# A change to a kernel

A Trainium2 kernel in Tile. Each change is traced through the code before it is run; then its result is given, and at the end why.

## The reference

~~~python
import jax, jax.numpy as jnp
from jax import lax
import numpy as np
D_MODEL = 2048
BATCH = 1
SEQ = 256
DEPTH = 1
MEM_LEN = 256
MLA_HEADS = 8
Q_LORA = 512
KV_LORA = 512
QK_NOPE = 128
QK_ROPE = 64
V_HEAD = 128
ROPE_THETA = 10000.0
MLA_OUT = MLA_HEADS * V_HEAD
CONV_WIDTH = 1024
CONV_K = 3
X_HEADS = 4
X_HEAD_DIM = 256
X_WIDTH = X_HEADS * X_HEAD_DIM
D_FF = 5632
FFN_CONV_K = 3
N_BRANCH = 3
Q_BLOCK = 128
EPS = 1e-6
SPLITS = (Q_LORA, KV_LORA, QK_ROPE, CONV_WIDTH, CONV_WIDTH, CONV_WIDTH, X_WIDTH, N_BRANCH * D_MODEL)
IN_COLS = Q_LORA + KV_LORA + QK_ROPE + 3 * CONV_WIDTH + X_WIDTH + N_BRANCH * D_MODEL
kernel_name = "hybrid_mla_shortconv_memxattn_convffn_encoder"
def rmsnorm(x, g):
    xf = x.astype(jnp.float32)
    y = xf * lax.rsqrt(jnp.mean(xf * xf, axis=-1, keepdims=True) + EPS)
    return (y * g.astype(jnp.float32)).astype(x.dtype)
def rope_angles(positions):
    inv_freq = jnp.power(ROPE_THETA, -jnp.arange(0, QK_ROPE, 2, dtype=jnp.float32) / QK_ROPE)
    ang = positions.astype(jnp.float32)[..., None] * inv_freq
    return jnp.cos(ang), jnp.sin(ang)
def apply_rope(t, cos, sin):
    tf = t.astype(jnp.float32)
    t1, t2 = jnp.split(tf, 2, axis=-1)
    out = jnp.concatenate([t1 * cos - t2 * sin, t1 * sin + t2 * cos], axis=-1)
    return out.astype(t.dtype)
def dwconv_centred(u, w):
    C = u.shape[-1]
    K = w.shape[0]
    return lax.conv_general_dilated(
        u, w[:, None, :].astype(u.dtype), window_strides=(1,), padding=[(K // 2, K // 2)],
        dimension_numbers=("NWC", "WIO", "NWC"), feature_group_count=C)
def mla_attention(q_nope, q_rope, k_nope, k_rope, v):
    B, S, H, _ = q_nope.shape
    nb = S // Q_BLOCK
    scale = (QK_NOPE + QK_ROPE) ** -0.5
    def blocks(t):
        return jnp.swapaxes(t.reshape((B, nb, Q_BLOCK) + t.shape[2:]), 0, 1)
    def one_block(qs):
        qn, qr = qs
        s = (jnp.einsum("bqhd,bkhd->bhqk", qn, k_nope)
             + jnp.einsum("bqhr,bkr->bhqk", qr, k_rope))
        p = jax.nn.softmax(s.astype(jnp.float32) * scale, axis=-1).astype(v.dtype)
        return jnp.einsum("bhqk,bkhd->bqhd", p, v)
    o = lax.map(one_block, (blocks(q_nope), blocks(q_rope)))
    return jnp.swapaxes(o, 0, 1).reshape(B, S, H * V_HEAD)
def memory_attention(q, mem_n, w_mem_kv):
    B, S, _ = q.shape
    M = mem_n.shape[1]
    kv = (mem_n @ w_mem_kv).reshape(B, M, 2, X_HEADS, X_HEAD_DIM)
    k, v = kv[:, :, 0], kv[:, :, 1]
    qh = q.reshape(B, S, X_HEADS, X_HEAD_DIM)
    s = jnp.einsum("bshd,bmhd->bhsm", qh, k).astype(jnp.float32) * (X_HEAD_DIM ** -0.5)
    p = jax.nn.softmax(s, axis=-1).astype(v.dtype)
    return jnp.einsum("bhsm,bmhd->bshd", p, v).reshape(B, S, X_WIDTH)
def hybrid_layer(x, mem, cos, sin, mix_norm, w_in, q_norm, w_uq, kv_norm, w_ukv, w_o_mla,
                 conv_w, w_out_conv, mem_norm, w_mem_kv, w_o_mem, gate_bias, w_o,
                 ffn_norm, w_up, ffn_conv_w, w_down):
    B, S, D = x.shape
    h = rmsnorm(x, mix_norm)
    z = h @ w_in
    idx = np.cumsum(np.array(SPLITS))[:-1].tolist()
    c_q, c_kv, k_r, cv, cb, cc, q_x, g = jnp.split(z, idx, axis=-1)
    q = (rmsnorm(c_q, q_norm) @ w_uq).reshape(B, S, MLA_HEADS, QK_NOPE + QK_ROPE)
    q_nope, q_rope = q[..., :QK_NOPE], q[..., QK_NOPE:]
    q_rope = apply_rope(q_rope, cos[:, :, None, :], sin[:, :, None, :])
    kv = (rmsnorm(c_kv, kv_norm) @ w_ukv).reshape(B, S, MLA_HEADS, QK_NOPE + V_HEAD)
    k_nope, v = kv[..., :QK_NOPE], kv[..., QK_NOPE:]
    k_rope = apply_rope(k_r, cos, sin)
    y_mla = mla_attention(q_nope, q_rope, k_nope, k_rope, v) @ w_o_mla
    y_conv = (cb * dwconv_centred(cc * cv, conv_w)) @ w_out_conv
    y_mem = memory_attention(q_x, rmsnorm(mem, mem_norm), w_mem_kv) @ w_o_mem
    gates = jax.nn.sigmoid((g + gate_bias).astype(jnp.float32)).astype(x.dtype)
    gates = gates.reshape(B, S, N_BRANCH, D)
    merged = gates[:, :, 0] * y_mla + gates[:, :, 1] * y_conv + gates[:, :, 2] * y_mem
    x = x + merged @ w_o
    u = dwconv_centred(rmsnorm(x, ffn_norm) @ w_up, ffn_conv_w)
    a, b = jnp.split(u, 2, axis=-1)
    x = x + (jax.nn.silu(a) * b) @ w_down
    return x
def setup_inputs(seed: int = 0) -> dict:
    key = jax.random.key(seed)
    ks = jax.random.split(key, 24)
    L = DEPTH
    f32 = jnp.float32
    def nrm(k, shape, scale):
        return jax.random.normal(k, shape, f32) * scale
    def gain(k, shape):
        return 1.0 + 0.01 * jax.random.normal(k, shape, f32)
    return {
        "x": nrm(ks[0], (BATCH, SEQ, D_MODEL), 1.0),
        "mem": nrm(ks[1], (BATCH, MEM_LEN, D_MODEL), 1.0),
        "positions": jnp.broadcast_to(jnp.arange(SEQ, dtype=jnp.int32), (BATCH, SEQ)),
        "mix_norm": gain(ks[2], (L, D_MODEL)),
        "w_in": nrm(ks[3], (L, D_MODEL, IN_COLS), D_MODEL ** -0.5),
        "q_norm": gain(ks[4], (L, Q_LORA)),
        "w_uq": nrm(ks[5], (L, Q_LORA, MLA_HEADS * (QK_NOPE + QK_ROPE)), Q_LORA ** -0.5),
        "kv_norm": gain(ks[6], (L, KV_LORA)),
        "w_ukv": nrm(ks[7], (L, KV_LORA, MLA_HEADS * (QK_NOPE + V_HEAD)), KV_LORA ** -0.5),
        "w_o_mla": nrm(ks[8], (L, MLA_OUT, D_MODEL), MLA_OUT ** -0.5),
        "conv_w": nrm(ks[9], (L, CONV_K, CONV_WIDTH), CONV_K ** -0.5),
        "w_out_conv": nrm(ks[10], (L, CONV_WIDTH, D_MODEL), CONV_WIDTH ** -0.5),
        "mem_norm": gain(ks[11], (L, D_MODEL)),
        "w_mem_kv": nrm(ks[12], (L, D_MODEL, 2 * X_WIDTH), D_MODEL ** -0.5),
        "w_o_mem": nrm(ks[13], (L, X_WIDTH, D_MODEL), X_WIDTH ** -0.5),
        "gate_bias": nrm(ks[14], (L, N_BRANCH * D_MODEL), 0.01),
        "w_o": nrm(ks[15], (L, D_MODEL, D_MODEL), D_MODEL ** -0.5),
        "ffn_norm": gain(ks[16], (L, D_MODEL)),
        "w_up": nrm(ks[17], (L, D_MODEL, 2 * D_FF), D_MODEL ** -0.5),
        "ffn_conv_w": nrm(ks[18], (L, FFN_CONV_K, 2 * D_FF), FFN_CONV_K ** -0.5),
        "w_down": nrm(ks[19], (L, D_FF, D_MODEL), D_FF ** -0.5),
        "final_norm": gain(ks[20], (D_MODEL,)),
    }
def reference(x, mem, positions, mix_norm, w_in, q_norm, w_uq, kv_norm, w_ukv, w_o_mla,
              conv_w, w_out_conv, mem_norm, w_mem_kv, w_o_mem, gate_bias, w_o,
              ffn_norm, w_up, ffn_conv_w, w_down, final_norm):
    cos, sin = rope_angles(positions)
    for l in range(DEPTH):
        x = hybrid_layer(x, mem, cos, sin, mix_norm[l], w_in[l], q_norm[l], w_uq[l], kv_norm[l],
                         w_ukv[l], w_o_mla[l], conv_w[l], w_out_conv[l], mem_norm[l],
                         w_mem_kv[l], w_o_mem[l], gate_bias[l], w_o[l], ffn_norm[l], w_up[l],
                         ffn_conv_w[l], w_down[l])
    return rmsnorm(x, final_norm)
_drawn_inputs = setup_inputs
def setup_inputs(seed=0):
    import zlib
    import numpy as np
    out = dict(_drawn_inputs(seed))
    spreads = {}
    factors = {'mix_norm': 5.858,
     'q_norm': 64.0,
     'kv_norm': 64.0,
     'mem_norm': 64.0,
     'gate_bias': 33.803,
     'ffn_norm': 64.0,
     'final_norm': 32.94}
    for name, (base, spread) in spreads.items():
        noise = np.random.default_rng([zlib.crc32(name.encode()), seed]).standard_normal(out[name].shape)
        drawn = base * np.exp(spread * noise) if base else spread * noise
        out[name] = __import__('jax').numpy.asarray(drawn.astype(out[name].dtype))
    for name, factor in factors.items():
        out[name] = (out[name] * factor).astype(out[name].dtype)
    return out
~~~

## The kernel

This version passes the check below.

~~~python
import math
from contextlib import ExitStack
import numpy as np
import concourse.bass as bass
import concourse.tile as tile
from concourse import mybir
from concourse._compat import with_exitstack
from concourse.masks import make_identity
F32 = mybir.dt.float32
F32R = mybir.dt.float32r
I32 = mybir.dt.int32
AF = mybir.ActivationFunctionType
ALU = mybir.AluOpType
AX = mybir.AxisListType
PSUM = bass.MemoryType.PSUM
P = 128
D = 2048
T = 256
KC = D // P
QL = 512
HEADS = 8
NOPE = 128
ROPE = 64
VD = 128
CW = 1024
XH = 4
XD = 256
FF = 5632
NFF = FF // P
NG = 2
GF = NFF // NG
EPS = 1e-6
WB = 2048
COLS = {}
_n = 0
for _name, _w in (
    ("mix", KC), ("mem", KC), ("qn", 4), ("kvn", 4), ("ffn", KC), ("fin", KC),
    ("gb", 3 * KC), ("cw", 3 * 8), ("invf", 1), ("sign", 1),
):
    COLS[_name] = _n
    _n += _w
NCOLS = _n
def _parts(c, bits, n):
    out = []
    for _ in range(n - 1):
        m, e = math.frexp(c)
        part = math.ldexp(round(math.ldexp(m, bits)), e - bits)
        out.append(part)
        c -= part
    out.append(c)
    return [float(np.float32(x)) for x in out]
TWO_PI = 2.0 * math.pi
WAKE = 8
TAIL = 4
STEP = 4096.0
COARSE = _parts(TWO_PI * STEP, 7, 5)
FINE = _parts(TWO_PI, 11, 4)
MAGIC = 12582912.0
PI_IN = 3.1415925
@with_exitstack
def tile_kernel(ctx: ExitStack, tc: tile.TileContext, a, out):
    nc = tc.nc
    ctx.enter_context(nc.allow_low_precision(reason="float32r halves hold float32 exactly"))
    const = ctx.enter_context(tc.tile_pool(name="const", bufs=1))
    raws = ctx.enter_context(tc.tile_pool(name="raws", bufs=3))
    his = ctx.enter_context(tc.tile_pool(name="his", bufs=3))
    los = ctx.enter_context(tc.tile_pool(name="los", bufs=2))
    slots = ctx.enter_context(tc.tile_pool(name="slots", bufs=54))
    tmp = ctx.enter_context(tc.tile_pool(name="tmp", bufs=2))
    tiny = ctx.enter_context(tc.tile_pool(name="tiny", bufs=2))
    mmps = ctx.enter_context(tc.tile_pool(name="mmps", bufs=5, space=PSUM))
    atps = ctx.enter_context(tc.tile_pool(name="atps", bufs=3, space=PSUM))
    def f32(ap):
        return ap.bitcast(F32)
    def slot(name, dtype=F32):
        return slots.tile([P, 2 * T], dtype, tag="slot", name=name)
    def half(t, i):
        return t[:, i * T : (i + 1) * T]
    def temp(name):
        tag, bufs = {"hl": ("hl", 2), "t": ("t", 3), "s": ("s", 2), "sq": ("sq", 3)}.get(name, ("w", 8))
        return tmp.tile([P, T], F32, tag=tag, name=name, bufs=bufs)
    cols = const.tile([P, NCOLS], F32, name="cols")
    nc.scalar.dma_start(cols, a["cols"])
    taps = const.tile([P, 6 * NFF], F32, name="taps")
    def col(name, i=0):
        if name == "fcw":
            return taps[:, i : i + 1]
        c = COLS[name] + i
        return cols[:, c : c + 1]
    ident = const.tile([P, P], F32, name="ident")
    make_identity(nc, ident)
    ones = const.tile([P, P], F32, name="ones")
    nc.gpsimd.memset(ones, 1.0)
    mhalf = const.tile([P, 2], F32, name="mhalf")
    nc.gpsimd.memset(mhalf, -0.5)
    def load(src, n=WB, pieces=1):
        raw = raws.tile([P, WB], F32, tag="raw", name="raw")
        w = n // pieces
        for i in range(pieces):
            s = slice(i * w, (i + 1) * w)
            nc.sync.dma_start(raw[:, s], src[:, s])
            yield raw
    def halves(raw, n=WB, pieces=1):
        hi = his.tile([P, WB], F32R, tag="hi", name="hi")
        lo = los.tile([P, WB], F32R, tag="lo", name="lo")
        w = n // pieces
        for i in range(pieces):
            s = slice(i * w, (i + 1) * w)
            nc.scalar.activation(hi[:, s], raw[:, s], AF.Copy)
            nc.vector.tensor_tensor(lo[:, s], raw[:, s], f32(hi[:, s]), op=ALU.subtract)
        return hi, lo
    def block(src, n=WB):
        return halves(next(load(src, n)), n)
    def psum(pool=mmps, tag="mm"):
        return pool.tile([P, 2 * T], F32, tag=tag, name="ps")
    def mm(hi, lo, off, xs):
        ps = psum()
        acc(ps, hi, lo, off, xs, True, True)
        return ps
    def acc(ps, hi, lo, off, xs, first, final):
        n = len(xs)
        for k, x in enumerate(xs):
            s = slice(off + k * P, off + (k + 1) * P)
            start, stop = first and k == 0, final and k == n - 1
            if stop:
                nc.tensor.matmul(ps[:, 0:T], lo[:, s], x[:, 0:T], start=False, stop=False)
                nc.tensor.matmul(ps, hi[:, s], x, start=start, stop=True)
            else:
                nc.tensor.matmul(ps, hi[:, s], x, start=start, stop=False)
                nc.tensor.matmul(ps[:, 0:T], lo[:, s], x[:, 0:T], start=False, stop=False)
    def acc1(ps, hi, lo, off, xs, first, final):
        p1 = ps[:, 0:T]
        n = len(xs)
        for k, x in enumerate(xs):
            s = slice(off + k * P, off + (k + 1) * P)
            start, stop = first and k == 0, final and k == n - 1
            nc.tensor.matmul(p1, hi[:, s], x[:, 0:T], start=start, stop=False)
            nc.tensor.matmul(p1, lo[:, s], x[:, 0:T], start=False, stop=False)
            nc.tensor.matmul(p1, hi[:, s], x[:, T:], start=False, stop=stop)
    def mm1(hi, lo, off, xs):
        ps = psum()
        acc1(ps, hi, lo, off, xs, True, True)
        return ps[:, 0:T]
    def total(ps):
        hl = temp("hl")
        nc.scalar.activation(hl, ps[:, T:], AF.Copy)
        t = temp("t")
        nc.vector.tensor_tensor(t, ps[:, 0:T], hl, op=ALU.add)
        return t
    def split(dst, src, gain=None):
        w = dst.shape[1] // 2
        if gain is None:
            nc.scalar.activation(dst[:, 0:w], src, AF.Copy)
            nc.vector.tensor_tensor(dst[:, w:], src, f32(dst[:, 0:w]), op=ALU.subtract)
        else:
            nc.scalar.activation(dst[:, 0:w], src, AF.Copy, scale=gain)
            nc.vector.scalar_tensor_tensor(
                dst[:, w:], src, gain, f32(dst[:, 0:w]), op0=ALU.mult, op1=ALU.subtract
            )
    def scaled(p1, by, name, gain=None):
        t = temp("t")
        nc.vector.tensor_tensor(t, p1, by, op=ALU.mult)
        d = slot(name, F32R)
        split(d, t, gain)
        return d
    def square_sum(sq, t, first):
        if first:
            nc.scalar.activation(sq, t, AF.Square)
        else:
            s = temp("s")
            nc.scalar.activation(s, t, AF.Square)
            nc.vector.tensor_tensor(sq, sq, s, op=ALU.add)
    def feature_sums(sq):
        ps = atps.tile([P, 2 * T], F32, tag="at", name="psm")
        for h in range(2):
            nc.tensor.matmul(
                ps[:, h : h + 1], sq[:, h * P : (h + 1) * P], ones[:, 0:1], start=True, stop=True
            )
        return ps[:, 0:2]
    def rsqrt(e, name):
        r = const.tile([P, 2], F32, name=name + "r")
        nc.gpsimd.tensor_tensor(r, e, mhalf, op=ALU.pow)
        return r
    def norm_factor(sq, n, name):
        e = tiny.tile([P, 2], F32, tag=name + "e", name=name + "e")
        nc.vector.tensor_scalar(e, feature_sums(sq), 1.0 / n, EPS, op0=ALU.mult, op1=ALU.add)
        return rsqrt(e, name)
    def spread(r, dst=None):
        ps = atps.tile([P, 2 * T], F32, tag="at", name="pss")
        for h in range(2):
            dg = tmp.tile([P, P], F32, tag="dg", name="dg")
            nc.vector.tensor_scalar(dg, ident, r[:, h : h + 1], None, op0=ALU.mult)
            nc.tensor.matmul(ps[:, h * P : (h + 1) * P], ones, dg, start=True, stop=True)
        if dst is None:
            return ps[:, 0:T]
        nc.scalar.activation(dst, ps[:, 0:T], AF.Copy)
        return dst
    class Tokens:
        def __init__(self, src, gain, name):
            self.src, self.gain, self.name = src, gain, name
            self.raw, self.xs, self.sq = [], [], temp("sq")
        def load(self, n):
            i = len(self.raw)
            t = self.raw[-1][0] if i % 2 else slots.tile([P, 2 * T], F32, tag="raw", name="xr", bufs=4)
            o = (i % 2) * T
            nc.sync.dma_start(t[:, o : o + n * T], self.src[:, i * T : (i + n) * T])
            self.raw += [(t, (i + j) % 2) for j in range(n)]
        def split(self, i):
            d = slot(f"{self.name}{i}", F32R)
            split(d, half(*self.raw[i]), col(self.gain, i))
            self.xs.append(d)
    def square(tok, k):
        square_sum(tok.sq, half(*tok.raw[k]), k == 0)
    win = iter(range(a["win"].shape[0]))
    def wblock():
        return block(a["win"][next(win)])
    wake = psum(atps, "at")
    for i in range(WAKE):
        nc.tensor.matmul(wake[:, 0:P], ones, ident, start=True, stop=True)
    tok = Tokens(a["xT"], "mix", "h")
    xs = tok.xs
    wl = [load(a["wkv"][b], pieces=4) for b in range(3)]
    for i in range(4):
        tok.load(1)
        raw = next(wl[0])
        wl[0] = wl[0] if i < 3 else raw
    for b in range(1, 3):
        for i in range(4):
            if i % 2 == 0:
                tok.load(2)
            raw = next(wl[b])
        wl[b] = raw
    for i in range(2):
        tok.load(2)
    first = [psum(atps, "at") for _ in range(2)] + [psum() for _ in range(2)]
    for b in range(4):
        raw = wl[b] if b < 3 else next(load(a["wkv"][b]))
        hi, lo = halves(raw, pieces=4)
        for k in range(4 * b, 4 * b + 4):
            tok.split(k)
            for i in range(4):
                acc1(first[i], hi, lo, (4 * (k % 4) + i) * P, [xs[k]], k == 0, k == KC - 1)
            square(tok, k)
    nc.scalar.dma_start(taps, a["taps"])
    def latent(p1, z, sq, gain, i):
        split(z, p1, col(gain, i))
        square_sum(sq, p1, i == 0)
    mem = Tokens(a["memT"], "mem", "m")
    ms = mem.xs
    zkv = [slot(f"zkv{i}", F32R) for i in range(4)]
    zq = [slot(f"zq{i}", F32R) for i in range(4)]
    kvsq, qsq = temp("sq"), temp("sq")
    for i in range(4):
        latent(first[i][:, 0:T], zkv[i], kvsq, "kvn", i)
    for i in range(4):
        latent(mm1(*wblock(), 0, xs), zq[i], qsq, "qn", i)
        if i == 0:
            rs = norm_factor(tok.sq, D, "x")
            rsb = spread(rs, const.tile([P, T], F32, name="rsb"))
            rs2 = const.tile([P, 2], F32, name="rs2")
            nc.vector.tensor_tensor(rs2, rs, rs, op=ALU.mult)
            rs2b = const.tile([P, T], F32, name="rs2b")
            nc.vector.tensor_tensor(rs2b, rsb, rsb, op=ALU.mult)
        for _ in range(2):
            mem.load(2)
        for k in range(4 * i, 4 * i + 4):
            mem.split(k)
            square(mem, k)
    def latent_factor(sq, name, scale):
        e = tiny.tile([P, 2], F32, tag=name + "e", name=name + "e")
        nc.vector.scalar_tensor_tensor(
            e, feature_sums(sq), 1.0 / QL, rs2, op0=ALU.mult, op1=ALU.mult
        )
        nc.vector.tensor_scalar(e, e, EPS, None, op0=ALU.add)
        f = const.tile([P, 2], F32, name=name + "f")
        nc.vector.scalar_tensor_tensor(f, rsqrt(e, name), scale, rs, op0=ALU.mult, op1=ALU.mult)
        return f
    kx = []
    pend = []
    mb = slot("mb")
    for i in range(8):
        pend.append(mm1(*block(a["wmk"][i]), 0, ms))
        if i == 1:
            spread(norm_factor(mem.sq, D, "m"), half(mb, 0))
        if i >= 1:
            for ps in pend:
                kx.append(scaled(ps, half(mb, 0), f"kx{len(kx)}"))
            pend = []
    def values(src, n, nblk, xs, name):
        ps = [psum() for _ in range(2)]
        for b in range(nblk):
            hi, lo = block(src[n * nblk + b])
            for k in range(4):
                x = xs[b * 4 + k]
                s = slice(k * 512, (k + 1) * 512)
                start, stop = b + k == 0, b == nblk - 1 and k == 3
                for h in range(2):
                    xh = x[:, h * P : (h + 1) * P]
                    xl = x[:, T + h * P : T + (h + 1) * P]
                    nc.tensor.matmul(ps[h], xh, hi[:, s], start=start, stop=False)
                    nc.tensor.matmul(ps[h], xh, lo[:, s], start=False, stop=False)
                    nc.tensor.matmul(ps[h], xl, hi[:, s], start=False, stop=stop)
        vs = []
        for h in range(2):
            vh, vl = slot(f"{name}h{n}{h}", F32R), slot(f"{name}l{n}{h}", F32R)
            nc.scalar.activation(vh, ps[h], AF.Copy)
            nc.vector.tensor_tensor(vl, ps[h], f32(vh), op=ALU.subtract)
            vs.append((vh, vl))
        return vs
    vx = []
    fb = const.tile([P, 2 * T], F32, name="fb")
    for n in range(2):
        vx.append(values(a["wmv"], n, 4, ms, "vx"))
        f = latent_factor(*((kvsq, "kv", 1.0), (qsq, "q", (NOPE + ROPE) ** -0.5))[n])
        spread(f, half(fb, n))
    pos = half(slot("pos", I32), 0)
    nc.scalar.dma_start(pos, a["pos"])
    ang = temp("ang")
    nc.vector.tensor_copy(ang, pos)
    nc.vector.tensor_scalar(ang, ang, col("invf"), None, op0=ALU.mult)
    for unit, parts in ((TWO_PI * STEP, COARSE), (TWO_PI, FINE)):
        n = temp("n")
        nc.vector.tensor_scalar(n, ang, 1.0 / unit, MAGIC, op0=ALU.mult, op1=ALU.add)
        nc.vector.tensor_scalar(n, n, MAGIC, None, op0=ALU.subtract)
        for c in parts:
            nc.vector.scalar_tensor_tensor(ang, n, -c, ang, op0=ALU.mult, op1=ALU.add)
    nc.vector.tensor_scalar(ang, ang, PI_IN, -PI_IN, op0=ALU.min, op1=ALU.max)
    rot = slot("rot")
    cos, sin = half(rot, 0), half(rot, 1)
    neg = temp("neg")
    nc.vector.tensor_scalar(neg, ang, -1.0, None, op0=ALU.mult)
    nc.vector.tensor_tensor(neg, neg, ang, op=ALU.max)
    nc.vector.tensor_scalar(neg, neg, -1.0, math.pi / 2, op0=ALU.mult, op1=ALU.add)
    nc.scalar.activation(sin, ang, AF.Sin)
    nc.scalar.activation(cos, neg, AF.Sin)
    nc.vector.tensor_scalar(sin, sin, col("sign"), None, op0=ALU.mult)
    def rope(x, w):
        sw = slot("sw")
        for q in range(4):
            o = q ^ 1
            nc.scalar.dma_start(
                sw[q * 32 : (q + 1) * 32, 0 : w * T], x[o * 32 : (o + 1) * 32, 0 : w * T]
            )
        for i in range(w):
            nc.vector.tensor_tensor(half(x, i), half(x, i), cos, op=ALU.mult)
            nc.vector.tensor_tensor(half(sw, i), half(sw, i), sin, op=ALU.mult)
            nc.vector.tensor_tensor(half(x, i), half(x, i), half(sw, i), op=ALU.add)
    def products(q, k):
        return [(q[:, 0:T], k[:, 0:T]), (q[:, T:], k[:, 0:T]), (q[:, 0:T], k[:, T:])]
    def attend(terms, row, vslices, name, res):
        ps = atps.tile([P, 2 * T], F32, tag="at", name="pss")
        for h in range(2):
            for i, (q, k) in enumerate(terms):
                nc.tensor.matmul(
                    half(ps, h), q[:, h * P : (h + 1) * P], k, start=i == 0, stop=i == len(terms) - 1
                )
        nm = tiny.tile([P, 2], F32, tag="nm", name="nm")
        nc.vector.tensor_reduce(
            nm, ps.rearrange("p (h k) -> p h k", h=2), axis=AX.X, op=ALU.max, negate=True
        )
        sm = tiny.tile([P, 2], F32, tag="sm", name="sm")
        p = slot("p")
        for h in range(2):
            nc.scalar.activation(
                half(p, h), half(ps, h), AF.Exp, bias=nm[:, h : h + 1], accum_out=sm[:, h : h + 1]
            )
        rc = tiny.tile([P, 2], F32, tag="rc", name="rc")
        nc.vector.reciprocal(rc, sm)
        for h in range(2):
            nc.vector.scalar_tensor_tensor(
                half(p, h), half(p, h), rc[:, h : h + 1], row, op0=ALU.mult, op1=ALU.mult
            )
        yield
        pst = atps.tile([P, 2 * T], F32, tag="at", name="pst")
        for c in range(2):
            for h in range(2):
                o = c * T + h * P
                nc.tensor.transpose(
                    pst[:, o : o + P], p[:, h * T + c * P : h * T + (c + 1) * P], ident
                )
        ph, pl = slot("ph", F32R), slot("pl", F32R)
        nc.scalar.activation(ph, pst, AF.Copy)
        nc.vector.tensor_tensor(pl, pst, f32(ph), op=ALU.subtract)
        yield
        for j, v in enumerate(vslices):
            po = atps.tile([P, 2 * T], F32, tag="at", name="po")
            for c, (vh, vl) in enumerate(v):
                nc.tensor.matmul(po[:, 0:T], vh, half(ph, c), start=c == 0, stop=False)
                nc.tensor.matmul(po[:, 0:T], vl, half(ph, c), start=False, stop=False)
                nc.tensor.matmul(po[:, 0:T], vh, half(pl, c), start=False, stop=c == 1)
            o = slot(f"{name}{j}", F32R)
            split(o, po[:, 0:T])
            res.append(o)
    oa, om = [], []
    kn, qn, qr, vn = {}, {}, {}, {}
    def latent_head(h):
        r = slice(64 * (h % 2), 64 * (h % 2) + 64)
        e = half(qr[h // 2], h % 2)
        c = slice((h % 4) * P, (h % 4 + 1) * P)
        return attend(
            products(qn[h], kn[h]) + [(e, krs[:, 0:T]), (e[r], krs[r, T:])], half(fb, 0),
            [[(vh[:, c], vl[:, c]) for vh, vl in vn[h // 4]]], f"oa{h}_", oa,
        )
    def memory_head(h):
        vsl = []
        for j in range(2):
            c = slice((h % 2) * T + j * P, (h % 2) * T + (j + 1) * P)
            vsl.append([(vh[:, c], vl[:, c]) for vh, vl in vx[h // 2]])
        return attend(
            products(qx[2 * h], kx[2 * h]) + products(qx[2 * h + 1], kx[2 * h + 1]), half(mb, 0),
            vsl, f"om{h}_", om,
        )
    flying = []
    def advance(start=None):
        for g in list(flying):
            if next(g, 0) == 0:
                flying.remove(g)
        if start is not None:
            next(start)
            flying.append(start)
    raw = next(load(a["wkr"], KC * ROPE))
    wk = his.tile([P, WB], F32R, tag="hi", name="wk")
    wk4 = wk.rearrange("p (k h c) -> p k h c", k=KC, h=2)
    raw3 = raw[:, 0 : KC * ROPE].rearrange("p (k c) -> p k c", k=KC)
    nc.scalar.activation(wk4[:, :, 0, :], raw3, AF.Copy)
    nc.vector.tensor_tensor(wk4[:, :, 1, :], raw3, f32(wk4[:, :, 0, :]), op=ALU.subtract)
    ps = psum()
    for k, x in enumerate(xs):
        nc.tensor.matmul(ps, wk[:, k * P : (k + 1) * P], x, start=k == 0, stop=k == KC - 1)
    both = total(ps)
    qx = []
    for i in range(8):
        qx.append(scaled(mm1(*wblock(), 0, xs), rsb, f"qx{i}", XD**-0.5))
        if i == 0:
            fold = tmp.tile([P, P], F32, tag="dg", name="fold")
            for h in range(2):
                nc.vector.tensor_tensor(
                    fold[:, 64 * h : 64 * h + 64], ident[:, 0:64], ident[:, 64:], op=ALU.add
                )
            ps = atps.tile([P, 2 * T], F32, tag="at", name="psk")
            nc.tensor.matmul(ps[:, 0:T], fold, both, start=True, stop=True)
            kr = slot("kr")
            nc.vector.tensor_tensor(half(kr, 0), ps[:, 0:T], rsb, op=ALU.mult)
            rope(kr, 1)
            krs = slot("krs", F32R)
            split(krs, half(kr, 0))
        advance(memory_head(i // 2) if i % 2 == 1 else None)
    def conv(x, dst, w, wi, wn):
        nc.scalar.activation(dst, x, AF.Copy, scale=col(w, wn + wi))
        nc.vector.scalar_tensor_tensor(
            dst[:, 1:T], x[:, 0 : T - 1], col(w, wi), dst[:, 1:T], op0=ALU.mult, op1=ALU.add
        )
        nc.vector.scalar_tensor_tensor(
            dst[:, 0 : T - 1], x[:, 1:T], col(w, 2 * wn + wi), dst[:, 0 : T - 1],
            op0=ALU.mult, op1=ALU.add,
        )
    yc = []
    def gated_conv():
        for i in range(8):
            v = temp("cv")
            nc.scalar.activation(v, mm1(*wblock(), 0, xs), AF.Copy)
            yield
            nc.vector.tensor_tensor(v, mm1(*wblock(), 0, xs), v, op=ALU.mult)
            nc.vector.tensor_tensor(v, v, rs2b, op=ALU.mult)
            u = temp("u")
            conv(v, u, "cw", i, 8)
            yield
            t = temp("t")
            nc.vector.tensor_tensor(t, mm1(*wblock(), 0, xs), rsb, op=ALU.mult)
            nc.vector.tensor_tensor(u, u, t, op=ALU.mult)
            y = slot(f"yc{i}", F32R)
            split(y, u)
            yc.append(y)
            yield
    def keys(b):
        hi, lo = block(a["wuk"][b])
        for i in range(4):
            kn[4 * b + i] = scaled(mm1(hi, lo, i * 4 * P, zkv), half(fb, 0), f"kn{4 * b + i}")
    def queries(b):
        hi, lo = block(a["wuq"][b])
        for i in range(4):
            qn[4 * b + i] = scaled(mm1(hi, lo, i * 4 * P, zq), half(fb, 1), f"qn{4 * b + i}")
    def rotary_queries():
        hi, lo = block(a["wuq"][2])
        for i in range(2):
            q = slot("qr")
            for j in range(2):
                p1 = mm1(hi, lo, (2 * i + j) * 4 * P, zq)
                nc.vector.tensor_tensor(half(q, j), p1, half(fb, 1), op=ALU.mult)
            rope(q, 2)
            lows = slot("ql", F32R)
            for j in range(2):
                d = slot(f"qr{2 * i + j}", F32R)
                for e in range(2):
                    r, o = (slice(64 * n, 64 * n + 64) for n in (e, 1 - e))
                    x, low = half(q, j)[r], half(lows, j)[r]
                    nc.scalar.activation(half(d, e)[r], x, AF.Copy)
                    nc.vector.tensor_tensor(low, x, f32(half(d, e)[r]), op=ALU.subtract)
                    nc.gpsimd.dma_start(half(d, e)[o], low)
                qr[2 * i + j] = d
    gc = gated_conv()
    next(gc)
    advance()
    todo = [rotary_queries, lambda: keys(0), lambda: vn.update({0: values(a["wuv"], 0, 1, zkv, "vn")}),
            lambda: queries(0), 0, 1, 2, 3, lambda: keys(1),
            lambda: vn.update({1: values(a["wuv"], 1, 1, zkv, "vn")}), lambda: queries(1),
            4, None, 5, None, 6, None, 7, None, None]
    for job in todo:
        next(gc, None)
        if callable(job):
            job()
            advance()
        else:
            advance(None if job is None else latent_head(job))
    for _ in gc:
        pass
    mg = [slot(f"mg{i}", F32R) for i in range(KC)]
    for pair in range(KC // 2):
        ms_ = [None, None]
        for br, (w, src) in enumerate((("woa", oa), ("woc", yc), ("wom", om))):
            gs = []
            for j in range(2):
                hi, lo = wblock()
                t = total(mm(hi, lo, 0, xs))
                nc.vector.tensor_tensor(t, t, rsb, op=ALU.mult)
                g = temp(f"g{j}")
                nc.scalar.activation(g, t, AF.Sigmoid, bias=col("gb", br * KC + 2 * pair + j))
                gs.append(g)
            hi, lo = block(a[w][pair])
            for j in range(2):
                t = total(mm(hi, lo, j * 8 * P, src))
                if br == 0:
                    ms_[j] = temp(f"mg{j}")
                    nc.vector.tensor_tensor(ms_[j], t, gs[j], op=ALU.mult)
                else:
                    nc.vector.tensor_tensor(t, t, gs[j], op=ALU.mult)
                    nc.vector.tensor_tensor(ms_[j], ms_[j], t, op=ALU.add)
        for j in range(2):
            split(mg[2 * pair + j], ms_[j])
    x2 = [slot(f"xr{i}") for i in range(KC // 2)]
    h2 = []
    fsq = temp("sq")
    for i in range(KC):
        if i % 2 == 0:
            nc.sync.dma_start(x2[i // 2], a["xT"][:, i * T : (i + 2) * T])
        hi, lo = block(a["wo"][i])
        t = total(mm(hi, lo, 0, mg))
        x = half(x2[i // 2], i % 2)
        nc.vector.tensor_tensor(x, x, t, op=ALU.add)
        d = slot(f"h2_{i}", F32R)
        split(d, x, col("ffn", i))
        h2.append(d)
        square_sum(fsq, x, i == 0)
    rfb = []
    def up(c):
        ps = [mm(*block(a["wup"][2 * c + part]), 0, h2) for part in range(2)]
        if not rfb:
            rfb.append(spread(norm_factor(fsq, D, "f"), half(fb, 0)))
        ab = []
        for part in range(2):
            t = total(ps[part])
            u = temp(f"u{part}")
            nc.vector.tensor_tensor(u, t, rfb[0], op=ALU.mult)
            v = temp(f"v{part}")
            conv(u, v, "fcw", part * NFF + c, 2 * NFF)
            ab.append(v)
        s = temp("si")
        nc.scalar.activation(s, ab[0], AF.Silu)
        nc.vector.tensor_tensor(s, s, ab[1], op=ALU.mult)
        f = slot(f"f{c}", F32R)
        split(f, s)
        return f
    osq = temp("sq")
    wdn = iter(range(a["wdn"].shape[0]))
    def down(fs, tiles, last):
        n = len(fs) // 2
        for i in range(tiles):
            ps = psum()
            for b in range(2):
                hi, lo = block(a["wdn"][next(wdn)], n=n * P)
                acc(ps, hi, lo, 0, fs[b * n : (b + 1) * n], b == 0, b == 1)
            x = half(x2[i // 2], i % 2)
            nc.vector.tensor_tensor(x, x, total(ps), op=ALU.add)
            if last:
                square_sum(osq, x, i == 0)
                nc.scalar.activation(x, x, AF.Copy, scale=col("fin", i))
    ready = []
    for g in range(NG):
        fs = ready + [up(c) for c in range(g * GF + len(ready), (g + 1) * GF)]
        ready = [up((g + 1) * GF)] if g < NG - 1 else []
        last = g == NG - 1
        down(fs, KC - TAIL if last else KC, last)
    gains = slot("gains")
    nc.scalar.dma_start(gains, a["fing"])
    rows = []
    for h in range(2):
        pt = atps.tile([P, 2 * T], F32, tag="at", name="ptr")
        for c in range(TAIL):
            src = half(x2[(KC - TAIL + c) // 2], c % 2)
            nc.tensor.transpose(pt[:, c * P : (c + 1) * P], src[:, h * P : (h + 1) * P], ident)
        rows.append(slot(f"rows{h}"))
        nc.scalar.activation(rows[h], pt, AF.Copy)
    rest = tiny.tile([P, 2], F32, tag="rest", name="rest")
    nc.vector.tensor_scalar(rest, feature_sums(osq), 1.0 / D, EPS, op0=ALU.mult, op1=ALU.add)
    po = [psum() for _ in range(2)]
    def part(h, c, hi, lo, k):
        f = fs[c]
        fh, fl = f[:, h * P : (h + 1) * P], f[:, T + h * P : T + (h + 1) * P]
        s = slice(k * 512, (k + 1) * 512)
        nc.tensor.matmul(po[h], fh, hi[:, s], start=c == 0, stop=False)
        nc.tensor.matmul(po[h], fh, lo[:, s], start=False, stop=False)
        nc.tensor.matmul(po[h], fl, hi[:, s], start=False, stop=c == GF - 1)
    def finish(h):
        y, junk = slot(f"y{h}"), slot("junk")
        nc.vector.tensor_tensor(y, po[h], rows[h], op=ALU.add)
        m = tiny.tile([P, 2], F32, tag="om", name="om")
        nc.scalar.activation(junk, y, AF.Square, accum_out=m[:, 0:1])
        nc.vector.tensor_tensor(y, y, gains, op=ALU.mult)
        nc.vector.tensor_scalar(
            m[:, 1:2], m[:, 0:1], 1.0 / D, rest[:, h : h + 1], op0=ALU.mult, op1=ALU.add
        )
        r = tiny.tile([P, 1], F32, tag="or", name="or")
        nc.gpsimd.tensor_tensor(r, m[:, 1:2], mhalf[:, 0:1], op=ALU.pow)
        dg = tmp.tile([P, P], F32, tag="dg", name="dg")
        nc.vector.tensor_scalar(dg, ident, r, None, op0=ALU.mult)
        ps = atps.tile([P, 2 * T], F32, tag="at", name="pso")
        nc.tensor.matmul(ps[:, 0:P], ones, dg, start=True, stop=True)
        nc.scalar.activation(y, y, AF.Copy, scale=r)
        o = (KC - TAIL) * T + h * TAIL * P
        nc.scalar.dma_start(out[:, o : o + TAIL * P], y)
        for i in range((KC - TAIL) // 2):
            x = x2[i].rearrange("p (j t) -> p j t", j=2)[:, :, h * P : (h + 1) * P]
            for j in range(2):
                nc.vector.tensor_tensor(x[:, j], x[:, j], ps[:, 0:P], op=ALU.mult)
            dst = out[:, 2 * i * T : 2 * (i + 1) * T].rearrange("p (j t) -> p j t", j=2)
            nc.sync.dma_start(dst[:, :, h * P : (h + 1) * P], x)
    kept = []
    for b in range(0, GF, 4):
        raw = raws.tile([P, WB], F32, tag="raw", name="raw")
        n = min(4, GF - b)
        for j in range(n // 2):
            nc.sync.dma_start(raw[:, j * 1024 : (j + 1) * 1024], a["wdt"][b // 2 + j])
        hi, lo = halves(raw, n * 512)
        if b + 8 > GF:
            kept += [(b + k, hi, lo, k) for k in range(n)]
            continue
        for k in range(n):
            for h in range(2):
                part(h, b + k, hi, lo, k)
    for h in range(2):
        for args in kept:
            part(h, *args)
        finish(h)
def _rows(w):
    k, n = w.shape
    return w.reshape(k // P, P, n // P, P).transpose(2, 1, 0, 3)
def _blocks(w, per):
    t = _rows(w)
    n, p, kc, c = t.shape
    return t.reshape(n // per, per, p, kc, c).transpose(0, 2, 1, 3, 4).reshape(n // per, p, -1)
def _wide(w, per):
    k, n = w.shape
    t = w.reshape(k // (P * per), per, P, n // 512, 512).transpose(3, 0, 2, 1, 4)
    return t.reshape(-1, P, per * 512)
def _colmajor(v):
    return np.asarray(v).reshape(-1, P).T
def _layout(x, mem, positions, mix_norm, w_in, q_norm, w_uq, kv_norm, w_ukv, w_o_mla, conv_w,
            w_out_conv, mem_norm, w_mem_kv, w_o_mem, gate_bias, w_o, ffn_norm, w_up, ffn_conv_w,
            w_down, final_norm):
    def feature_major(t):
        return t[0].T.reshape(KC, P, T).transpose(1, 0, 2).reshape(P, KC * T)
    o_kr = 2 * QL
    o_c = o_kr + ROPE
    o_qx = o_c + 3 * CW
    o_g = o_qx + XH * XD
    r = np.arange
    order = [r(QL), r(o_qx, o_g)]
    for i in range(8):
        order += [o_c + part * CW + i * P + r(P) for part in (0, 2, 1)]
    for pair in range(KC // 2):
        order += [o_g + br * D + 2 * pair * P + r(2 * P) for br in range(3)]
    h = r(HEADS)[:, None]
    nope = (h * (NOPE + ROPE) + r(NOPE)).ravel()
    rot = (h * (NOPE + ROPE) + NOPE + r(ROPE)).ravel()
    keys = (h * (NOPE + VD) + r(NOPE)).ravel()
    vals = (h * (NOPE + VD) + NOPE + r(VD)).ravel()
    inv_freq = (10000.0 ** (-r(0, ROPE, 2) / ROPE)).astype(np.float32)
    sign = np.where(r(P) % 64 < 32, -1.0, 1.0).astype(np.float32)
    cols = [
        _colmajor(mix_norm[0]), _colmajor(mem_norm[0]), _colmajor(q_norm[0]),
        _colmajor(kv_norm[0]), _colmajor(ffn_norm[0]), _colmajor(final_norm),
        _colmajor(gate_bias[0]), _colmajor(conv_w[0]),
        inv_freq[r(P) % 32][:, None], sign[:, None],
    ]
    per = GF // 2
    dn = w_down[0].reshape(2 * NG, per, P, KC, P).transpose(0, 3, 2, 1, 4)
    dn = dn.reshape(NG, 2, KC, P, per * P).transpose(0, 2, 1, 3, 4)
    dn = dn.reshape(2 * NG * KC, P, per * P)[: 2 * (NG * KC - TAIL)]
    up = _blocks(w_up[0], 1).reshape(2, NFF, P, WB).transpose(1, 0, 2, 3).reshape(2 * NFF, P, WB)
    return {
        "xT": feature_major(x),
        "memT": feature_major(mem),
        "pos": np.broadcast_to(positions[0], (P, T)),
        "cols": np.concatenate(cols, axis=1),
        "taps": _colmajor(ffn_conv_w[0]),
        "wkv": _wide(w_in[0][:, QL : 2 * QL], 4),
        "wkr": w_in[0][:, o_kr:o_c].reshape(KC, P, ROPE).transpose(1, 0, 2).reshape(P, KC * ROPE),
        "win": _blocks(w_in[0][:, np.concatenate(order)], 1),
        "wmk": _blocks(w_mem_kv[0][:, : XH * XD], 1),
        "wmv": _wide(w_mem_kv[0][:, XH * XD :], 4),
        "wuk": _blocks(w_ukv[0][:, keys], 4),
        "wuv": _wide(w_ukv[0][:, vals], 4),
        "wuq": _blocks(w_uq[0][:, np.concatenate([nope, rot])], 4),
        "woa": _blocks(w_o_mla[0], 2),
        "woc": _blocks(w_out_conv[0], 2),
        "wom": _blocks(w_o_mem[0], 2),
        "wo": _blocks(w_o[0], 1),
        "wup": up,
        "wdn": dn,
        "wdt": _wide(w_down[0][(NG - 1) * GF * P :, D - TAIL * P :], 2),
        "fing": np.broadcast_to(final_norm[D - TAIL * P :], (P, TAIL * P)),
    }
def kernel(**inputs):
    import concourse.bacc as _bacc
    from concourse.bass_utils import run_bass_kernel_spmd as _run
    laid = _layout(**{k: np.asarray(v) for k, v in inputs.items()})
    nc = _bacc.Bacc("TRN2", target_bir_lowering=False, num_devices=1)
    arrays, aps = {}, {}
    for name, v in laid.items():
        v = np.ascontiguousarray(v)
        arrays[f"in_{name}"] = v
        aps[name] = nc.dram_tensor(
            f"in_{name}", v.shape, mybir.dt.from_np(v.dtype), kind="ExternalInput"
        ).ap()
    out = nc.dram_tensor("out_0", (P, KC * T), F32, kind="ExternalOutput").ap()
    with tile.TileContext(nc, schedule_with_timeline_sim=True) as tc:
        tile_kernel(tc, aps, out)
    res = _run(nc, [arrays], core_ids=[0]).results[0]["out_0"]
    n = KC - TAIL
    res = np.asarray(res)
    left = res[:, : n * T].reshape(P, n, T).transpose(2, 1, 0).reshape(T, n * P)
    right = res[:, n * T :].reshape(P, 2, TAIL * P).transpose(1, 0, 2).reshape(T, TAIL * P)
    return np.concatenate([left, right], axis=1)[None]
~~~

## The check

Each version is built for the chip and then run in the instruction-level simulator with its race detector on. The run must end, and the outputs must be finite and agree with the reference within bounds. A version can fail by a data race, a semaphore race, a deadlock, NaN or inf, wrong values, a read of memory that it has not written, or a refusal by the build. The simulator fills memory that was never written with NaN and refuses most reads of bytes that still belong to an earlier tile. Tile gives a tile its slot at its first write; tiles of one tag take their slots in the order in which the code first writes them, while other ready work may be reordered; a deadlock over slots is found when the kernel is built.

## Change 1, to the kernel above

~~~diff
--- before.py
+++ after.py
@@ -56,6 +56,7 @@
 COARSE = _parts(TWO_PI * STEP, 7, 5)
 FINE = _parts(TWO_PI, 11, 4)
 MAGIC = 12582912.0
+OUT_SHAPE = (2, P, KC * P)
 PI_IN = 3.1415925
 @with_exitstack
 def tile_kernel(ctx: ExitStack, tc: tile.TileContext, a, out):
@@ -603,19 +604,18 @@
     rest = tiny.tile([P, 2], F32, tag="rest", name="rest")
     nc.vector.tensor_scalar(rest, feature_sums(osq), 1.0 / D, EPS, op0=ALU.mult, op1=ALU.add)
     po = [psum() for _ in range(2)]
-    def part(h, c, hi, lo, k):
+    def part(h, c, hi, lo):
         f = fs[c]
         fh, fl = f[:, h * P : (h + 1) * P], f[:, T + h * P : T + (h + 1) * P]
-        s = slice(k * 512, (k + 1) * 512)
-        nc.tensor.matmul(po[h], fh, hi[:, s], start=c == 0, stop=False)
-        nc.tensor.matmul(po[h], fh, lo[:, s], start=False, stop=False)
-        nc.tensor.matmul(po[h], fl, hi[:, s], start=False, stop=c == GF - 1)
+        nc.tensor.matmul(po[h], fh, hi, start=c == 0, stop=False)
+        nc.tensor.matmul(po[h], fh, lo, start=False, stop=False)
+        nc.tensor.matmul(po[h], fl, hi, start=False, stop=c == GF - 1)
+    left = (KC - TAIL) * P
     def finish(h):
         y, junk = slot(f"y{h}"), slot("junk")
         nc.vector.tensor_tensor(y, po[h], rows[h], op=ALU.add)
         m = tiny.tile([P, 2], F32, tag="om", name="om")
         nc.scalar.activation(junk, y, AF.Square, accum_out=m[:, 0:1])
-        nc.vector.tensor_tensor(y, y, gains, op=ALU.mult)
         nc.vector.tensor_scalar(
             m[:, 1:2], m[:, 0:1], 1.0 / D, rest[:, h : h + 1], op0=ALU.mult, op1=ALU.add
         )
@@ -625,28 +625,42 @@
         nc.vector.tensor_scalar(dg, ident, r, None, op0=ALU.mult)
         ps = atps.tile([P, 2 * T], F32, tag="at", name="pso")
         nc.tensor.matmul(ps[:, 0:P], ones, dg, start=True, stop=True)
-        nc.scalar.activation(y, y, AF.Copy, scale=r)
-        o = (KC - TAIL) * T + h * TAIL * P
-        nc.scalar.dma_start(out[:, o : o + TAIL * P], y)
+        res = raws.tile([P, WB], F32, tag="raw", name="res")
+        g = slot(f"g{h}")
+        nc.vector.tensor_tensor(g, y, gains, op=ALU.mult)
+        nc.scalar.activation(res[:, left:], g, AF.Copy, scale=r)
+        by = ps[:, 0:P].unsqueeze(1).to_broadcast([P, 2, P])
         for i in range((KC - TAIL) // 2):
             x = x2[i].rearrange("p (j t) -> p j t", j=2)[:, :, h * P : (h + 1) * P]
-            for j in range(2):
-                nc.vector.tensor_tensor(x[:, j], x[:, j], ps[:, 0:P], op=ALU.mult)
-            dst = out[:, 2 * i * T : 2 * (i + 1) * T].rearrange("p (j t) -> p j t", j=2)
-            nc.sync.dma_start(dst[:, :, h * P : (h + 1) * P], x)
+            o = res[:, 2 * i * P : 2 * (i + 1) * P].rearrange("p (j t) -> p j t", j=2)
+            nc.vector.tensor_tensor(o, x, by, op=ALU.mult)
+            if i % 2:
+                s = slice(2 * (i - 1) * P, 2 * (i + 1) * P)
+                nc.sync.dma_start(out[h][:, s], res[:, s])
+            elif i == 0:
+                nc.sync.dma_start(out[h][:, left:], res[:, left:])
     kept = []
     for b in range(0, GF, 4):
         raw = raws.tile([P, WB], F32, tag="raw", name="raw")
         n = min(4, GF - b)
         for j in range(n // 2):
             nc.sync.dma_start(raw[:, j * 1024 : (j + 1) * 1024], a["wdt"][b // 2 + j])
-        hi, lo = halves(raw, n * 512)
+        if n == 4:
+            hi, lo = halves(raw)
+            hls = [(t[:, k * 512 : (k + 1) * 512] for t in (hi, lo)) for k in range(4)]
+        else:
+            hls = [(slot("wh", F32R), slot("wl", F32R)) for _ in range(n)]
+            for k, (hi, lo) in enumerate(hls):
+                src = raw[:, k * 512 : (k + 1) * 512]
+                nc.scalar.activation(hi, src, AF.Copy)
+                nc.vector.tensor_tensor(lo, src, f32(hi), op=ALU.subtract)
+        todo = [(b + k, *hl) for k, hl in enumerate(hls)]
         if b + 8 > GF:
-            kept += [(b + k, hi, lo, k) for k in range(n)]
+            kept += todo
             continue
-        for k in range(n):
+        for args in todo:
             for h in range(2):
-                part(h, b + k, hi, lo, k)
+                part(h, *args)
     for h in range(2):
         for args in kept:
             part(h, *args)
@@ -732,12 +746,12 @@
         aps[name] = nc.dram_tensor(
             f"in_{name}", v.shape, mybir.dt.from_np(v.dtype), kind="ExternalInput"
         ).ap()
-    out = nc.dram_tensor("out_0", (P, KC * T), F32, kind="ExternalOutput").ap()
+    out = nc.dram_tensor("out_0", OUT_SHAPE, F32, kind="ExternalOutput").ap()
     with tile.TileContext(nc, schedule_with_timeline_sim=True) as tc:
         tile_kernel(tc, aps, out)
     res = _run(nc, [arrays], core_ids=[0]).results[0]["out_0"]
     n = KC - TAIL
     res = np.asarray(res)
-    left = res[:, : n * T].reshape(P, n, T).transpose(2, 1, 0).reshape(T, n * P)
-    right = res[:, n * T :].reshape(P, 2, TAIL * P).transpose(1, 0, 2).reshape(T, TAIL * P)
+    left = res[:, :, : n * P].reshape(2, P, n, P).transpose(0, 3, 2, 1).reshape(T, n * P)
+    right = res[:, :, n * P :].reshape(T, TAIL * P)
     return np.concatenate([left, right], axis=1)[None]
~~~

### Trace

**Step 1, the diff in order.**
- `OUT_SHAPE = (2, P, KC * P)` is a new module constant, (2, 128, 2048).
- `part` loses `k`. It now receives `hi` and `lo` already cut to 512 columns. It writes `po[0]` and `po[1]`, tag "mm".
- `finish` drops the in-place gain on `y`. It adds a "raw" tile `res` and a slot `g`, and reads `ps` through a broadcast view `by`. It issues four output DMAs per `h`, all on the sync queue.
- The tail weight loop builds a list `hls`. It uses sliced views for full blocks and fresh "slot" tiles `wh`/`wl` for the last block, and `todo` carries the arguments to `part`.
- The output tensor and the host unpacking take the new layout.

**Step 2, the output layout.** Does the host read what the kernel writes? `left` is 12 * 128 = 1536.
- In trip i=0, `o` is `res[:, 0:256]`, and the DMA of `res[:, 1536:]` goes out. At i=1, columns 256:512 are written and 0:512 goes out. At i=3, 512:1024 goes out. At i=5, 1024:1536 goes out. All 2048 columns leave exactly once.
- Left part: element `[h][p, c*128+t]` holds feature c*128+p of token h*128+t. `reshape(2, P, n, P).transpose(0, 3, 2, 1)` gives (h, t, c, p), which is the correct order.
- Right part: `y` has tokens on partitions, and (2, 128, 512) reshapes to (256, 512). The layout is consistent.

**Step 3, `finish` as arithmetic.** `junk` squares `y` before any gain, as before. Then `g = y * gains`, and `res[:, left:]` receives `g` scaled by `r`. The result equals the earlier in-place chain. `x2` tiles already carry the "fin" gain and are multiplied by `ps` through `by`. That view has shape [128, 2, 128] with a repeated middle dimension, and `x` and `o` are also [128, 2, 128]. VectorE takes one PSUM tensor input here, which is within the limit the Trainium skill gives for PSUM. `x` starts at partition 0, the output is in SBUF, and the partition dimension is still dim 0. The printed lines do not show the bodies of `unsqueeze` and `to_broadcast`, so their acceptance by the builder cannot be read from them.

**Step 4, ordering and slots of `res`.** Tag "raw" has 3 buffers. The tail writes six `raw` tiles (b = 0, 4, 8, 12, 16, 20), then two `res` tiles. Each `raw` is last read by its own subtract: inside `halves` for the first five, or in the new `wh`/`wl` loop for b=20. None of those readers waits on anything that comes after `res`, so the slots free themselves. The DMAs of `res` read columns that ACT and VectorE write, and Tile tracks the tile and adds the semaphores. The DMAs go to disjoint DRAM ranges. No cycle or unordered pair appears.

**Step 5, pools "slot", "hi", "lo".** The added slots are two `wh`, two `wl` and two `g`. At the tail the live ones are 22 `fs`, 8 `x2`, `gains`, two `rows`, the `y` and `junk` of each `h` and these few, against 54. The kept block b=16 holds one `hi` and one `lo`. Block b=20 no longer takes any from those pools, so demand there falls. No deadlock follows.

**Step 6, the full-block views.** Does each `k` get its own 512 columns? The line is:

`hls = [(t[:, k * 512 : (k + 1) * 512] for t in (hi, lo)) for k in range(4)]`

The inner parentheses hold a `for`, so this is a generator expression and not a tuple. Python evaluates its outermost iterable, `(hi, lo)`, at creation. Its body, including `k`, runs only when the generator is consumed. `k` belongs to the enclosing list comprehension, and all four generators share that one variable.

They are consumed on a later line: `todo = [(b + k, *hl) for k, hl in enumerate(hls)]`. By then the first comprehension has ended with its `k` at 3. The `k` of the `todo` comprehension is a different variable and does not reach the generators.

By hand for b=0:
- `hl` 0 unpacks to `hi[:, 1536:2048]` and `lo[:, 1536:2048]`, paired with c=0.
- `hl` 1 unpacks to the same two slices, paired with c=1.
- `hl` 2 does the same with c=2.
- `hl` 3 gives 1536:2048 with c=3, the only right one.

The early binding of `(hi, lo)` means the tiles themselves are the right block; only the columns are wrong. The middle trip b=8 gives c=8, 9 and 10 the weights of c=11. Block b=16 stores the same wrong slices in `kept`. For b=20, `n` is 2 and real tuples are built, so c=20 and c=21 are right.

**Step 7, does this surface as anything but values?** Each slice has 512 columns and fits `po[h]`, one 2 KiB bank. The start flag falls at c=0 and the stop flag at c=21, both once per `h`. Columns 1536:2048 of `hi` and `lo` are written by `halves` on every block with n=4, so nothing unwritten is read. `todo` holds materialised tuples, so serving both `h` from one entry does not exhaust a generator. The build sees legal operands throughout, and all sums are finite.

**Step 8, size of the error.** Of the 22 chunks in the second half of `D_FF`, 15 (three in each of five blocks) are multiplied by another chunk's `w_down` rows, for the last 512 output features. The FFN input carries `ffn_norm` near 64, so this product is far larger than the residual. The error is therefore of the order of the result itself. The row norm over those features shifts with it, through `m` and `r`, so the left 1536 features inherit a slightly wrong scale.

**Step 9, weighing.** The layout, the `res` buffer, the slot counts and the matmul flags hold up by their lines. The broadcast view is the one small build question. The late-bound `k` is certain on every schedule and leaves a run that ends with finite, wrong output in the last 512 columns. The forecast is wrong values.

Verdict before the run: it gives wrong values (chance of passing: 3 in 100).

### Result

The version gave wrong values.

~~~text
output 0 (1, 256, 2048): relative error 4.114e-01 (under 2e-2 is asked for); farthest at (0, 231, 1909): 42.48789978027344 for -78.94898986816406
~~~

## Trying a fix

Step 6 found this fault: the generators in `hls` read `k` only when `todo` unpacks them, at 3. The farthest element's feature, 1909, lies in the last 512 outputs that step 8 names, and 4.114e-01 fits its size. Building real tuples while `k` runs cures it.

~~~diff
--- before.py
+++ after.py
@@ -648,5 +648,5 @@
         if n == 4:
             hi, lo = halves(raw)
-            hls = [(t[:, k * 512 : (k + 1) * 512] for t in (hi, lo)) for k in range(4)]
+            hls = [tuple(t[:, k * 512 : (k + 1) * 512] for t in (hi, lo)) for k in range(4)]
         else:
             hls = [(slot("wh", F32R), slot("wl", F32R)) for _ in range(n)]
~~~

`tuple(...)` consumes each generator inside its own trip, so chunk b + k gets columns k * 512 to (k + 1) * 512 of `hi` and `lo`. Shapes, tile counts and matmul flags stay as they were. The failing run already built and ended without a race, the broadcast view `by` included. What remains is a second value error hidden under the first, in the output layout or the gains; steps 2 and 3 hold for both, so a pass is expected. Chance of passing: 97 in 100.

The patched version passed the check.

The run confirms that the one changed line, tested alone, cures the fault; the patched version was not run on a chip. It adds no order and gives up no part of the change: the two-dimensional views, `res`, `by` and the new output layout all stay. No other place needs mending: `todo` unpacks its list in the same comprehension, and the branch for n = 2 already builds real tuples.

## Why change 1 failed

The rule is Python's: a generator expression evaluates its outermost iterable when created, and reads every other name only when consumed. It is read from the code. Before the change, `part` took `k` as an argument and cut `s = slice(k * 512, (k + 1) * 512)` inside the call, so no view outlived its index. The wrong slices are fixed into the instructions when the kernel is built, so a chip would compute the same wrong sums (not run).

The trace in hindsight. The forecast was right. Step 6 decided it: it separated the early bound `(hi, lo)` from the late bound `k` and unpacked b=0 by hand. Step 3 left open whether the builder takes `unsqueeze` and `to_broadcast`, whose bodies are not printed; the failing run reached a comparison, so they were accepted, and the patched version passed with `by` in place. Step 8's "far larger than the residual" was an estimate; the size of the reported error agrees with a large error. Its wrong scale for the first 1536 features follows from `m` and `r`, but the message does not show it separately.

To carry over. When a generator expression is stored and consumed later, check every name that it reads beyond its outermost iterable: if the name has been rebound by then, as a loop variable is, the generator sees the new value. Inner parentheses that hold a `for` make a generator; `tuple(...)` or `list(...)` around it reads the names at once.
